# A change to a kernel

A Trainium2 kernel in Tile. Each change is traced through the code before it is run; then its result is given, and at the end why.

## The inputs

From the reference program:

~~~python
D_MODEL = 2048
BATCH = 1
SEQ = 256
DEPTH = 1
N_MIXERS = 3
HEAD_DIM = 64
N_HEADS = D_MODEL // HEAD_DIM
BRANCH = N_HEADS * HEAD_DIM
N_KV_A = N_HEADS // 8
KV_A = N_KV_A * HEAD_DIM
WINDOW = 128
BLOCK = 128
NORM_EPS = 1e-6
NEG = -1e30
A_COLS = BRANCH + 2 * KV_A + BRANCH
B_COLS = 4 * BRANCH
C_COLS = 4 * BRANCH + N_HEADS
HEAD_DIM_2 = 128
MOBA_HEADS = 8
MOBA_BLOCK = 256
MOBA_TOPK = 3
DSA_HEADS = 8
IDX_HEADS = 16
IDX_DIM = 64
DSA_TOPK_MAX = 256
D_FF = 4 * D_MODEL
ROPE_THETA = 10000.0
Q_CHUNK = 32
RMS_EPS = 1e-6
MOBA_W = MOBA_HEADS * HEAD_DIM_2
DSA_W = DSA_HEADS * HEAD_DIM_2
IN_SIZES = (3 * MOBA_W, 3 * DSA_W, IDX_HEADS * IDX_DIM, IDX_DIM, IDX_HEADS, D_MODEL, D_MODEL)
D_IN = 3 * MOBA_W + 3 * DSA_W + IDX_HEADS * IDX_DIM + IDX_DIM + IDX_HEADS + 2 * D_MODEL
_drawn_inputs = setup_inputs
def setup_inputs(seed=0):
    out = dict(first_inputs(seed))
    for name, value in second_inputs(seed + 1).items():
        if name != "x":
            out[name + "_2"] = value
    return out
def setup_inputs(seed=0):
    import zlib
    import numpy as np
    out = dict(_drawn_inputs(seed))
    spreads = {}
    factors = {'g_post': 2.715,
     'g_pre_mix_2': 2.948,
     'g_post_mix_2': 65.128,
     'g_pre_ffn_2': 69.134,
     'g_post_ffn_2': 120.921}
    for name, (base, spread) in spreads.items():
        noise = np.random.default_rng([zlib.crc32(name.encode()), seed]).standard_normal(out[name].shape)
        drawn = base * np.exp(spread * noise) if base else spread * noise
        out[name] = __import__('jax').numpy.asarray(drawn.astype(out[name].dtype))
    for name, factor in factors.items():
        out[name] = (out[name] * factor).astype(out[name].dtype)
    return out
~~~

## The kernel

This version passes the check below. Parts that the changes do not touch are left out, as marked.

~~~python
import contextlib
import math
import numpy as np
import concourse.bacc as bacc
import concourse.bass as bass
import concourse.tile as tile
from concourse import mybir
from concourse.bass_utils import run_bass_kernel_spmd
F32 = mybir.dt.float32
F32R = mybir.dt.float32r
AF = mybir.ActivationFunctionType
ALU = mybir.AluOpType
AX = mybir.AxisListType
PSUM = bass.MemoryType.PSUM
DRAM = bass.MemoryType.DRAM
T = 256
ADA_RATE = 0.32
GATE_RATE = 0.75
D = 2048
KT = D // 128
NEG = -1e30
SENT = -3e38
EPS = 1e-6
D_FF = 8192
FF_ROUND = 1024
N_ROUND = D_FF // FF_ROUND
SWA_SLOPES = [float(np.float32(2.0) ** np.float32(-8.0 * (i + 1) / 32)) for i in range(32)]
W2_UNITS = {"qi": [6144, 6656],
            "dsa": [(3072 + 512 * h, 4096 + 512 * h, 5120 + 512 * h) for h in range(2)],
            "moba": [(512 * h, 1024 + 512 * h, 2048 + 512 * h) for h in range(2)],
            "ga": [7248 + 512 * j for j in range(4)],
            "gb": [9296 + 512 * j for j in range(4)]}
def _build(nc, tc, I, OUT, top):
    def pool(es, name, bufs, **kw):
        return es.enter_context(tc.tile_pool(name=name, bufs=bufs, **kw))
    pc = pool(top, "pc", 1)
# ... lines 37 to 42 left out
    ptr = pool(top, "ptr", 3, space=PSUM)
    patt = pool(top, "patt", 1, space=PSUM)
    V, A, G, PE = nc.vector, nc.scalar, nc.gpsimd, nc.tensor
    def const(name, shape):
        t = pc.tile(shape, F32, name=name)
        nc.sync.dma_start(t, I[name])
        return t
    def bank(p, name):
        return p.tile([128, 512], F32, name=name)
    def half_tile(slot):
        return pht.tile([128, 2, 8, T], F32R, name=slot)
    def lhs(ht, hl, k, t):
        return ht[k // 8][:, hl, k % 8, t * 128:(t + 1) * 128]
    def split(src, shape, tag, pl):
        wh = pl.tile(shape, F32R, name="wh" + tag)
        wl = pl.tile(shape, F32R, name="wl" + tag)
        A.activation(wh, src, AF.Copy)
        V.tensor_tensor(wl, src, wh.bitcast(F32), op=ALU.subtract)
        return wh, wl
    def mm3(ps, ht, k, t, wh, wl, start, stop):
        PE.matmul(ps, lhs(ht, 0, k, t), wh, start=start, stop=False)
        PE.matmul(ps, lhs(ht, 0, k, t), wl, start=False, stop=False)
        PE.matmul(ps, lhs(ht, 1, k, t), wh, start=False, stop=stop)
    side, urgent = [], []
    def step(gens):
        while gens:
            try:
                next(gens[0])
                return
            except StopIteration:
                gens.pop(0)
    def drain(gens):
        while gens:
            step(gens)
    extra = []
    nsplit = [0]
    def split_pool():
        nsplit[0] += 1
        return extra[0] if extra and nsplit[0] % 9 >= 5 else psp
    def unit(w, u, ht, done, k0=0, nk=16, rate=0.0, lag=0, before=None, pace=0):
        ps = [bank(pacc, "acc") for _ in range(2)]
        parts = []
        due = 0.0
        nh = nk // 2
        def mms(t, n):
            wh, wl = parts[n]
            for kk in range(2):
                k = 2 * n + kk
                mm3(ps[t], ht, k0 + k, t, wh[:, kk], wl[:, kk], k == 0, k == nk - 1)
            if n == nh - 1:
                done(t, ps[t])
        for n in range(nh + lag):
            if n < nh:
                if n % 2 == 0:
                    if before:
                        before(n // 2)
                    rw = praw.tile([128, 4, 512], F32, name="rw")
                    src = w[u, n // 2].rearrange("p (k f) -> p k f", k=4)
                    if before and n == 0:
                        nc.sync.dma_start(rw[:, 0:2], src[:, 0:2])
                        nc.sync.dma_start(rw[:, 2:4], src[:, 2:4])
                    else:
                        nc.sync.dma_start(rw, src)
                parts.append(split(rw[:, 2 * (n % 2):2 * (n % 2) + 2], [128, 2, 512], "", split_pool()))
                mms(0, n)
            if n >= lag:
                mms(1, n - lag)
            for _ in range(pace):
                step(urgent)
            due += rate
            while due >= 1.0:
                step(side)
                due -= 1.0
    def evict_split(ht, k, t, src, n, scale=1.0):
        h = ht[k // 8]
        kk = k % 8
        oh = h[:, 0, kk:kk + n, t * 128:(t + 1) * 128]
        ol = h[:, 1, kk:kk + n, t * 128:(t + 1) * 128]
        A.activation(oh, src, AF.Copy, scale=scale)
        if scale == 1.0:
            V.tensor_tensor(ol, src, oh.bitcast(F32), op=ALU.subtract)
        else:
            V.scalar_tensor_tensor(ol, src, scale, oh.bitcast(F32), op0=ALU.mult, op1=ALU.subtract)
    def v3(ap, n=4):
        return ap.rearrange("p (k f) -> p k f", k=n)
    def to_operand(ht, k, t, nat, scale=1.0):
        tr = bank(ptr, "tr")
        for i in range(4):
            PE.transpose(tr[:, i * 128:(i + 1) * 128], nat[:, i * 128:(i + 1) * 128], ident)
        evict_split(ht, k, t, v3(tr), 4, scale)
    def rstd(ss, name):
        v = pst.tile([128, 1], F32, name=name + "v")
        r = pst.tile([128, 1], F32, name=name + "r")
        V.tensor_scalar(v, ss, 1.0 / D, EPS, op0=ALU.mult, op1=ALU.add)
        G.tensor_tensor(r, v, mhalf, op=ALU.pow)
        return r
    def scalar_of(src, c, name):
        o = pst.tile([128, 1], F32, name=name)
        V.tensor_scalar(o, src, c, None, op0=ALU.mult)
        return o
    mhalf = pc.tile([128, 1], F32, name="mhalf")
    V.memset(mhalf, -0.5)
    ones = pc.tile([128, 128], F32, name="ones")
    V.memset(ones, 1.0)
    gpre = const("gpre", [128, KT])
    P1 = contextlib.ExitStack()
    pada = pool(P1, "pada", 3)
    pa = pool(P1, "pa", 1)
    hA = [half_tile("A"), half_tile("B")]
    def load_xT(c):
        xr = pa.tile([128, 4, T], F32, name="xr", bufs=2)
        nc.sync.dma_start(xr, I["xT"][:, 4 * c:4 * c + 4])
        for i in range(4):
            k = 4 * c + i
            g = gpre[:, k:k + 1]
            oh = hA[k // 8][:, 0, k % 8]
            A.activation(oh, xr[:, i], AF.Copy, scale=g)
            V.scalar_tensor_tensor(hA[k // 8][:, 1, k % 8], xr[:, i], g, oh.bitcast(F32),
                                   op0=ALU.mult, op1=ALU.subtract)
    kv = [None, None]
    def keep(t, ps):
        kv[t] = ps
    unit(I["win1"], 0, hA, keep, before=load_xT)
    ident = const("ident", [128, 128])
    cT = const("cT", [128, KT])
    bT = const("bT", [128, 4, KT])
    gmixT = const("gmixT", [128, KT])
    gffnT = const("gffnT", [128, KT])
    distM = [const("dist0", [128, 128]), const("dist1", [128, 256])]
    causal = [const("caus0", [128, 128]), const("caus1", [128, 256])]
    sinkb = pc.tile([128, 32], F32, name="sinkb")
    nc.sync.dma_start(sinkb, I["sinks"][:].partition_broadcast(128))
    rope128 = const("rope128", [128, 2, 2, 64])
    rope64 = const("rope64", [128, 2, 2, 32])
    cs = pc.tile([128, KT], F32, name="cs")
    A.activation(cs, cT, AF.Tanh, scale=0.5)
    V.scalar_tensor_tensor(cs, cs, 1.0, cT, op0=ALU.add, op1=ALU.mult)
    V.tensor_scalar(cs, cs, 0.5, None, op0=ALU.mult)
    class AdaPool:
        def __init__(self, p):
            self.p = p
        def raw(self):
            return self.p.tile([128, 1024], F32, name="araw")
        def acc(self):
            return self.p.tile([128, 1024], F32, name="aacc", bufs=1)
        def row(self):
            return self.p.tile([128, 512], F32, name="arow", bufs=1)
    class AdaSlot:
        def __init__(self, slot):
            self.t = pht.tile([128, 4, 1024], F32, name=slot)
            self.n = 0
        def raw(self):
            self.n += 1
            return self.t[:, self.n % 3]
        def acc(self):
            return self.t[:, 3]
    ring = [AdaPool(pada)]
    def ada_sum(piece):
        acc = ring[0].acc()
        for k in range(KT):
            rw = ring[0].raw()
            nc.sync.dma_start(rw, I["wada"][piece, k])
            if k == 0:
                V.tensor_scalar(acc, rw, cs[:, k:k + 1], None, op0=ALU.mult)
            else:
                V.scalar_tensor_tensor(acc, rw, cs[:, k:k + 1], acc, op0=ALU.mult, op1=ALU.add)
            yield acc
    def ada_cols(first, p, out, which):
        for acc in ada_sum(first + p):
            yield
        ps = bank(ptr, "tr")
        for i in range(8):
            PE.matmul(ps[:, i:i + 1], acc[:, i * 128:(i + 1) * 128], ones[:, 0:1], start=True, stop=True)
        V.tensor_tensor(out[:, 8 * p:8 * p + 8], ps[:, 0:8], bT[:, which, 8 * p:8 * p + 8], op=ALU.add)
    def ada_rows(first, out, brow, grow):
        for p in range(2):
            for acc in ada_sum(first + p):
                yield
            for i in range(2):
                c0 = p * 1024 + i * 512
                br = ring[0].row()
                nc.sync.dma_start(br, brow[c0:c0 + 512].partition_broadcast(128))
                ps = bank(ptr, "tr")
                PE.matmul(ps, ones, acc[:, i * 512:(i + 1) * 512], start=True, stop=True)
                V.tensor_tensor(out[:, c0:c0 + 512], ps, br, op=ALU.add)
                gr = ring[0].row()
                nc.sync.dma_start(gr, grow[c0:c0 + 512].partition_broadcast(128))
                V.tensor_tensor(out[:, c0:c0 + 512], out[:, c0:c0 + 512], gr, op=ALU.mult)
    shT = [pc.tile([128, KT], F32, name=f"shT{i}") for i in range(2)]
    scT = [pc.tile([128, KT], F32, name=f"scT{i}") for i in range(2)]
    gains = [gmixT, gffnT]
    def ada_gain(i):
        V.scalar_tensor_tensor(scT[i], scT[i], 1.0, gains[i], op0=ALU.add, op1=ALU.mult)
        return
        yield
    side += [ada_cols(2, 0, scT[0], 1), ada_cols(2, 1, scT[0], 1), ada_gain(0), ada_cols(0, 0, shT[0], 0)]
    px = pool(P1, "px", 1)
    rr = []
    for t in range(2):
        ssx = pst.tile([128, 2], F32, name="ssx")
        for c in range(2):
            xs = px.tile([128, 1024], F32, name="xs")
            nc.sync.dma_start(xs, I["x"][t * 128:(t + 1) * 128, c * 1024:(c + 1) * 1024])
            A.activation(xs, xs, AF.Square, accum_out=ssx[:, c:c + 1])
        ss = pst.tile([128, 1], F32, name="ss")
        V.tensor_tensor(ss, ssx[:, 0:1], ssx[:, 1:2], op=ALU.add)
        r = rstd(ss, f"x{t}")
        rr.append((r, scalar_of(r, 0.125, f"xe{t}"), scalar_of(r, 0.5, f"xh{t}")))
    kTd = pa.tile([128, 4, T], F32, name="kTd")
    vn = pa.tile([128, 2, 256], F32, name="vn")
    for t in range(2):
        kn = pa.tile([128, 4, 2, 64], F32, name="kn")
# ... lines 255 to 257 left out
        tr = bank(ptr, "tr")
# ... lines 259 to 261 left out
    def swa_group(g, qTs, os):
        snk = sinkb[:, 8 * g:8 * g + 8]
        for t in range(2):
            nk = 128 * (t + 1)
            nb = t + 1
            mx = pst.tile([128, 8], F32, name="mx")
            den = pst.tile([128, 8], F32, name="den")
            es = pst.tile([128, 8], F32, name="es")
            po = bank(patt, "att")
            for hf in range(2):
                s = pa.tile([128, 4, 256], F32, name="s", bufs=2)
                sv = s[:, :, 0:nk]
                hs = slice(4 * hf, 4 * hf + 4)
                sps = [bank(ptr, "tr") for e in range(2)]
                for i in range(2):
                    for e in range(2):
                        PE.matmul(sps[e][:, i * nk:(i + 1) * nk], qTs[t][64 * e:64 * e + 64, 2 * hf + i],
                                  kTd[64 * e:64 * e + 64, g, 0:nk], start=True, stop=True)
                for i in range(2):
                    for e in range(2):
                        h = 2 * i + e
                        V.scalar_tensor_tensor(s[:, h, 0:nk], distM[t], -SWA_SLOPES[8 * g + 4 * hf + h],
                                               sps[e][:, i * nk:(i + 1) * nk], op0=ALU.mult, op1=ALU.add)
                yield
                V.tensor_reduce(mx[:, hs], sv, axis=AX.X, op=ALU.max)
                V.tensor_tensor(mx[:, hs], mx[:, hs], snk[:, hs], op=ALU.max)
                V.tensor_scalar(mx[:, hs], mx[:, hs], -1.0, None, op0=ALU.mult)
                for h in range(4):
                    hh = 4 * hf + h
                    A.activation(s[:, h, 0:nk], s[:, h, 0:nk], AF.Exp, bias=mx[:, hh:hh + 1],
                                 accum_out=den[:, hh:hh + 1])
                yield
                blocks = [(h, b) for h in range(4) for b in range(nb)]
                for b0 in range(0, len(blocks), 4):
                    tr = bank(ptr, "tr")
                    for i, (h, b) in enumerate(blocks[b0:b0 + 4]):
                        PE.transpose(tr[:, i * 128:(i + 1) * 128], s[:, h, b * 128:(b + 1) * 128], ident)
                    pT = pa.tile([128, 4, 128], F32, name="pT", bufs=2)
                    A.activation(pT, v3(tr), AF.Copy)
                    for i, (h, b) in enumerate(blocks[b0:b0 + 4]):
                        hh = 4 * hf + h
                        PE.matmul(po[:, hh * 64:(hh + 1) * 64], pT[:, i], vn[:, b, g * 64:(g + 1) * 64],
                                  start=b == 0, stop=b == nb - 1)
                    yield
            V.tensor_tensor(es, snk, mx, op=ALU.add)
            A.activation(es, es, AF.Exp)
            V.tensor_tensor(den, den, es, op=ALU.add)
            V.reciprocal(den, den)
            o = pa.tile([128, 512], F32, name="o", bufs=2)
            V.tensor_tensor(o.rearrange("p (h d) -> p h d", h=8), po.rearrange("p (h d) -> p h d", h=8),
                            den[:, :, None].to_broadcast([128, 8, 64]), op=ALU.mult)
            os.append(o)
            yield
    gA = [half_tile("C"), half_tile("D")]
    for g in range(4):
        qTs = [None, None]
        def q_done(t, ps):
            qn = pa.tile([128, 512], F32, name="qn", bufs=1)
            A.activation(qn, ps, AF.Copy, scale=rr[t][1])
            tr = bank(ptr, "tr")
            for p in range(4):
                PE.transpose(tr[:, p * 128:(p + 1) * 128], qn[:, p * 128:(p + 1) * 128], ident)
            qTs[t] = pa.tile([128, 4, 128], F32, name=f"qT{t}")
            A.activation(qTs[t], v3(tr), AF.Copy)
        unit(I["win1"], 1 + g, hA, q_done, rate=0.75)
        os = []
        urgent.append(swa_group(g, qTs, os))
        def z_done(t, ps):
            drain(urgent)
            tz = pa.tile([128, 512], F32, name="tz")
            A.activation(tz, ps, AF.Tanh, scale=rr[t][2])
            V.scalar_tensor_tensor(tz, tz, 1.0, os[t], op0=ALU.add, op1=ALU.mult)
            V.scalar_tensor_tensor(tz, ps, rr[t][2], tz, op0=ALU.mult, op1=ALU.mult)
            to_operand(gA, 4 * g, t, tz)
        unit(I["win1"], 5 + g, hA, z_done, rate=0.75, pace=2)
    drain(side)
    P1.close()
    def project_and_norm(es, w, ht, grow, xsrc, xdst, i, slots, first):
        with contextlib.ExitStack() as es:
            px = pool(es, "px", 1)
            yn = [px.tile([128, D], F32, name=f"yn{t}") for t in range(2)]
            ssy = [pst.tile([128, 4], F32, name=f"ssy{t}") for t in range(2)]
            out = [None, half_tile(slots[1])]
            if first:
                ring[0] = AdaSlot(slots[0])
                side.append(first)
            for j in range(4):
                if j == 3:
                    drain(side)
                    out[0] = half_tile(slots[0])
                    extra.append(spx)
                    nsplit[0] = -1
                def done(t, ps):
                    cc = slice(j * 512, (j + 1) * 512)
                    junk = pst.tile([128, 512], F32, name="junk", bufs=1)
                    A.activation(junk, ps, AF.Square, accum_out=ssy[t][:, j:j + 1])
                    if j == 3:
                        ss = pst.tile([128, 1], F32, name="ss")
                        V.tensor_reduce(ss, ssy[t], axis=AX.X, op=ALU.add)
                        r = rstd(ss, "y")
                    V.tensor_tensor(yn[t][:, cc], ps, grow[:, cc], op=ALU.mult)
                    if j == 3:
                        finish(t, r)
                def finish(t, r):
                    rows = slice(t * 128, (t + 1) * 128)
                    ss2 = pst.tile([128, 4], F32, name="ss2")
                    for c in range(4):
                        cc = slice(c * 512, (c + 1) * 512)
                        xp = px.tile([128, 512], F32, name="xp", bufs=4)
# ... lines 371 to 374 left out
                    ss = pst.tile([128, 1], F32, name="ss")
                    V.tensor_reduce(ss, ss2, axis=AX.X, op=ALU.add)
                    r = rstd(ss, "h")
                    dg = px.tile([128, 128], F32, name="diag")
                    A.activation(dg, ident, AF.Copy, scale=r)
                    for c in range(4):
# ... lines 381 to 383 left out
                        for k in range(4):
                            PE.matmul(tr[:, k * 128:(k + 1) * 128], xp[:, k * 128:(k + 1) * 128], dg,
                                      start=True, stop=True)
                        tmp = px.tile([128, 4, 128], F32, name="ntmp", bufs=1)
                        for k in range(4):
                            kk = 4 * c + k
                            src = tr[:, k * 128:(k + 1) * 128]
                            if k % 2:
                                V.tensor_scalar(tmp[:, k], src, scT[i][:, kk:kk + 1], shT[i][:, kk:kk + 1],
                                                op0=ALU.mult, op1=ALU.add)
                            else:
                                A.activation(tmp[:, k], src, AF.Identity, scale=scT[i][:, kk:kk + 1],
                                             bias=shT[i][:, kk:kk + 1])
                        evict_split(out, 4 * c, t, tmp, 4)
                xps = []
                unit(w, j, ht, done, lag=LAG if j == 3 else 0, rate=0.67 if first and j < 3 else 0.0)
        return out
    xsave = pdr.tile([T, D], F32, name="xsave")
    LAG = 7
    PX = contextlib.ExitStack()
    spx = pool(PX, "spx", 4, side="right")
    with contextlib.ExitStack() as P2:
        p2 = pool(P2, "p2", 1)
        grow = p2.tile([128, D], F32, name="gpost")
        nc.sync.dma_start(grow, I["gpost"][:].partition_broadcast(128))
        hT = project_and_norm(P2, I["wout1"], gA, grow, I["x"], xsave, 0, "AB", ada_cols(0, 1, shT[0], 0))
    def rope(pl, ps, t, tab, nh, half):
        c = tab[:, t, 0][:, None, :]
        sn = tab[:, t, 1][:, None, :]
        fa = pl.tile([128, 512], F32, name="ra", bufs=1)
        fb = pl.tile([128, 512], F32, name="rb", bufs=1)
        n = nh * 2 * half
        a = fa[:, 0:n].rearrange("p (h e d) -> p h e d", h=nh, e=2)
        b = fb[:, 0:n].rearrange("p (h e d) -> p h e d", h=nh, e=2)
        src = ps.rearrange("p (h e d) -> p h e d", h=nh, e=2)
        sh = [128, nh, half]
        for e in range(2):
            V.tensor_tensor(a[:, :, e], src[:, :, e], c.to_broadcast(sh), op=ALU.mult)
            V.tensor_tensor(b[:, :, e], src[:, :, 1 - e], sn.to_broadcast(sh), op=ALU.mult)
        V.tensor_tensor(a[:, :, 0], a[:, :, 0], b[:, :, 0], op=ALU.subtract)
        V.tensor_tensor(a[:, :, 1], a[:, :, 1], b[:, :, 1], op=ALU.add)
        return fa[:, 0:n]
    def transposed(out, nat):
        tr = bank(ptr, "tr")
        for p in range(4):
            PE.transpose(tr[:, p * 128:(p + 1) * 128], nat[:, p * 128:(p + 1) * 128], ident)
        A.activation(out, v3(tr), AF.Copy)
    def index_unit(j, lag):
        def done(t, ps):
            transposed(qiT[:, 4 * j:4 * j + 4, t * 128:(t + 1) * 128], rope(prp, ps, t, rope64, 8, 32))
        unit(I["win2"], j, hT, done, lag=lag)
    qiT = pht.tile([128, 8, T], F32, name="C")
    with contextlib.ExitStack() as PR:
# ... lines 437 to 441 left out
    PA = contextlib.ExitStack()
    ptz = pool(PA, "ptz", 2, side="right")
    ring[0] = AdaPool(pool(PA, "pada3", 3, side="right"))
    side += [ada_cols(8, 0, scT[1], 3), ada_cols(8, 1, scT[1], 3)]
    with contextlib.ExitStack() as P3a:
        prp = pool(P3a, "prp3", 1)
        pi = prp
        index_unit(1, 0)
        rw = praw.tile([128, KT, 80], F32, name="rw")
        nc.sync.dma_start(rw, I["wki"])
        ps = bank(pacc, "acc")
        for g in range(2):
            wkh, wkl = split(rw[:, 8 * g:8 * g + 8], [128, 8, 80], "", psp)
            for kk in range(8):
                k = 8 * g + kk
                xh, xl = (hT[g][:, e, kk] for e in range(2))
                PE.matmul(ps[0:80, 0:T], wkh[:, kk], xh, start=k == 0, stop=False)
                PE.matmul(ps[0:80, 0:T], wkh[:, kk], xl, start=False, stop=False)
                PE.matmul(ps[0:80, 0:T], wkl[:, kk], xh, start=False, stop=k == KT - 1)
        kw = pi.tile([80, T], F32, name="kw")
        A.activation(kw, ps[0:80, 0:T], AF.Copy)
        kiT = pi.tile([128, T], F32, name="kiT")
        wi = []
        for t in range(2):
# ... lines 466 to 468 left out
            kid = pi.tile([128, 2, 64], F32, name="kid")
            V.tensor_copy(kid, nat[:, None, :].to_broadcast([128, 2, 64]))
            w = pi.tile([128, 16], F32, name=f"wi{t}")
# ... lines 472 to 476 left out
        def index_mask(t):
            nk = 128 * (t + 1)
            hpb = 512 // nk
            sc = pi.tile([128, nk], F32, name=f"sc{t}")
            m = pi.tile([128, nk], F32, name=f"dm{t}")
            dmask.append(m)
            for b in range(8 // hpb):
# ... lines 484 to 489 left out
                for e in range(2):
                    rl = pi.tile([128, 512], F32, name="rl", bufs=2)
# ... lines 492 to 501 left out
            for i in range(8):
                m8 = pst.tile([128, 8], F32, name="m8")
# ... lines 504 to 511 left out
        SC = 128.0 ** -0.5
        pb = pool(P3a, "pb", 1)
        oT = [None, half_tile("D")]
        def attend(mask, qT, kT, vv, kt0):
            for t in range(2):
                nk = 128 * (t + 1)
                hpb = 512 // nk
                s = pb.tile([128, 4, 256], F32, name="s", bufs=2)
                sv = s[:, :, 0:nk]
                mx = pst.tile([128, 4], F32, name="mx4")
                den = pst.tile([128, 4], F32, name="den4")
# ... lines 523 to 544 left out
                for b0 in range(0, len(blocks), 4):
# ... lines 546 to 548 left out
                    pT = pb.tile([128, 4, 128], F32, name="pT", bufs=2)
# ... lines 550 to 557 left out
        def qkv(mask, us, kt0, rate):
            got = {}
            def done(n):
                def f(t, ps):
                    if t == 0:
                        if n == "q" and attending:
                            drain(urgent)
                        shape = [128, 2, 512] if n == "v" else [128, 4, T]
                        got[n] = pb.tile(shape, F32, name=n + "T", bufs=1 + (n == "k"))
                    if n == "v":
                        A.activation(got[n][:, t], ps, AF.Copy)
                    else:
                        transposed(got[n][:, :, t * 128:(t + 1) * 128], rope(prp, ps, t, rope128, 4, 64))
                return f
# ... lines 572 to 579 left out
        for hf in range(2):
            qkv(causal, [8 + 3 * hf + i for i in range(3)], 4 * hf, ADA_RATE)
        drain(side)
        def gate(u, rate, pace=0):
            th = [None, None]
            def done(t, ps):
                th[t] = ptz.tile([128, 512], F32, name=f"th{t}")
                A.activation(th[t], ps, AF.Tanh, scale=0.5)
            unit(I["win2"], u, hT, done, rate=rate, pace=pace)
            return th
        th = gate(14, 0.0, 2)
        drain(urgent)
    pgg = pool(P3, "pgg", 1)
    with contextlib.ExitStack() as P3b:
        pm = pool(P3b, "pm", 1)
        mix = [pm.tile([128, D], F32, name=f"mix{t}") for t in range(2)]
        gg1 = pgg.tile([128, D], F32, name="gg1")
        side.append(ada_rows(4, gg1, I["bgt1"], I["gpmix"]))
        side += [ada_cols(6, 0, shT[1], 2), ada_cols(6, 1, shT[1], 2), ada_gain(1)]
        for j in range(4):
            if j:
                th = gate(14 + j, GATE_RATE)
            unit(I["wmo"], j, oT,
                 lambda t, ps: V.scalar_tensor_tensor(mix[t][:, j * 512:(j + 1) * 512], th[t], 1.0, ps,
                                                      op0=ALU.add, op1=ALU.mult), 0, 8, rate=GATE_RATE)
        mT = [half_tile("C"), None]
        def dsa_out(j, th):
            def done(t, ps):
                m = mix[t][:, j * 512:(j + 1) * 512]
                V.scalar_tensor_tensor(th[t], th[t], 1.0, ps, op0=ALU.add, op1=ALU.mult)
                V.tensor_tensor(m, m, th[t], op=ALU.add)
                to_operand(mT, 4 * j, t, m, 0.5)
            unit(I["wdo"], j, oT, done, 8, 8, rate=GATE_RATE)
        for j in range(2):
            dsa_out(j, gate(18 + j, GATE_RATE))
        ths = [gate(20, GATE_RATE), gate(21, GATE_RATE)]
        mT[1] = half_tile("A")
        for j in range(2, 4):
            dsa_out(j, ths[j - 2])
        drain(side)
    PA.close()
    xsave2 = pdr.tile([T, D], F32, name="xsave2")
    PX = contextlib.ExitStack()
    spx = pool(PX, "spx4", 4, side="right")
    hF = project_and_norm(P3, I["wo"], mT, gg1, xsave, xsave2, 1, "BD", None)
    def ff1_unit(fT, r, j, lag, rate):
        def done(t, ps):
            rl = pft.tile([128, 512], F32, name="rl")
            A.activation(rl, ps, AF.Relu)
            V.scalar_tensor_tensor(rl, ps, 0.0, rl, op0=ALU.max, op1=ALU.mult)
            to_operand(fT, 4 * j, t, rl)
        unit(I["wf1"], 2 * r + j, hF, done, rate=rate, lag=lag)
    fT0 = [half_tile("A")]
    with contextlib.ExitStack() as PF:
# ... lines 634 to 638 left out
    with contextlib.ExitStack() as P5:
        pf = pool(P5, "pf", 1)
        pft = pool(P5, "pft", 2)
        ring[0] = AdaPool(pool(P5, "pada5", 3))
        gg2 = pf.tile([128, D], F32, name="gg2")
        side.append(ada_rows(10, gg2, I["bgt2"], I["gpffn"]))
        facc = [pf.tile([128, D], F32, name=f"facc{t}") for t in range(2)]
        xn = [pf.tile([128, D], F32, name=f"xf{t}") for t in range(2)]
        ssf = [pst.tile([128, 4], F32, name=f"ssf{t}") for t in range(2)]
        def ff1(r):
            fT = [half_tile("AC"[r % 2])] if r else fT0
            for j in range(r == 0, 2):
                ff1_unit(fT, r, j, 0, 0.5)
            return fT
        def ff2(r, fT):
            for j in range(4):
                def done(t, ps):
                    o = facc[t][:, j * 512:(j + 1) * 512]
                    if r == 0:
                        V.tensor_copy(o, ps)
                    else:
                        V.tensor_tensor(o, ps, o, op=ALU.add)
                    if r < N_ROUND - 1:
                        return
                    junk = pst.tile([128, 512], F32, name="junk", bufs=1)
                    A.activation(junk, o, AF.Square, accum_out=ssf[t][:, j:j + 1])
                    if j == 3:
                        ss = pst.tile([128, 1], F32, name="ss")
                        V.tensor_reduce(ss, ssf[t], axis=AX.X, op=ALU.add)
                        rs = rstd(ss, "y")
                    V.tensor_tensor(o, o, gg2[:, j * 512:(j + 1) * 512], op=ALU.mult)
                    if j == 3:
                        output(t, rs)
                unit(I["wf2"], 4 * r + j, fT, done, 0, 8, rate=0.5, lag=3 if r == N_ROUND - 1 and j == 3 else 0)
        def output(t, r):
            for c in range(4):
                cc = slice(c * 512, (c + 1) * 512)
                V.scalar_tensor_tensor(xn[t][:, cc], facc[t][:, cc], r, xn[t][:, cc], op0=ALU.mult, op1=ALU.add)
                nc.sync.dma_start(OUT[t * 128:(t + 1) * 128, cc], xn[t][:, cc])
# ... lines 678 to 685 left out
        ff2(N_ROUND - 1, prev)
def _tiles(w, cols):
    k = w.shape[0]
    out = np.empty((len(cols), k // 512, 128, 2048), np.float32)
    for u, c in enumerate(cols):
        out[u] = w[:, c:c + 512].reshape(k // 512, 4, 128, 512).transpose(0, 2, 1, 3).reshape(k // 512, 128, 2048)
    return out
def _columns(v, n=KT):
    return np.ascontiguousarray(v.reshape(n, 128).T)
def _layout(x, g_pre, g_post, w_in_a, w_out_a, sinks_a, c_2, w_ada_2, b_ada_2, g_pre_mix_2, g_post_mix_2,
            w_in_2, w_moba_out_2, w_dsa_out_2, w_o_2, g_pre_ffn_2, g_post_ffn_2, w_ff1_2, w_ff2_2):
    f = np.float32
    every = list(range(0, D, 512))
    a = {}
    xs = np.asarray(x)[0]
    a["x"] = np.ascontiguousarray(xs)
    a["xT"] = np.ascontiguousarray(xs.T.reshape(KT, 128, T).transpose(1, 0, 2))
    a["gpre"] = _columns(g_pre[0])
    a["gpost"] = g_post[0]
    a["win1"] = _tiles(w_in_a[0], [2048] + every + [2560 + c for c in every])
    a["wout1"] = _tiles(w_out_a[0], every)
    a["sinks"] = sinks_a[0]
    a["cT"] = _columns(c_2[0])
    wada = w_ada_2[0].reshape(KT, 128, 12, 1024)
    a["wada"] = np.ascontiguousarray(wada.transpose(2, 0, 1, 3))
    b = b_ada_2[0].reshape(6, D)
    a["bT"] = np.ascontiguousarray(np.stack([_columns(b[i]) for i in (0, 1, 3, 4)], axis=1))
    a["bgt1"] = b[2]
    a["bgt2"] = b[5]
    a["gmixT"] = _columns(g_pre_mix_2[0])
    a["gffnT"] = _columns(g_pre_ffn_2[0])
    a["gpmix"] = g_post_mix_2[0]
    a["gpffn"] = g_post_ffn_2[0]
    w2 = w_in_2[0]
    cols = list(W2_UNITS["qi"])
    for n in ("dsa", "moba"):
        for u in W2_UNITS[n]:
            cols += list(u)
    cols += W2_UNITS["ga"] + W2_UNITS["gb"]
    a["win2"] = _tiles(w2, cols)
    a["wki"] = np.ascontiguousarray(w2[:, 7168:7248].reshape(KT, 128, 80).transpose(1, 0, 2))
    a["wmo"] = _tiles(w_moba_out_2[0], every)
    a["wdo"] = _tiles(w_dsa_out_2[0], every)
    a["wo"] = _tiles(w_o_2[0], every)
    a["wf1"] = _tiles(w_ff1_2[0], list(range(0, D_FF, 512)))
    w = w_ff2_2[0]
    a["wf2"] = np.concatenate([_tiles(w[r * FF_ROUND:(r + 1) * FF_ROUND], every) for r in range(N_ROUND)])
    a["ident"] = np.eye(128, dtype=f)
    qi = np.arange(128)[:, None]
    kj = np.arange(256)[None, :]
    d1 = (qi + 128 - kj).astype(f)
    bad = f(1e33)
    d1 = np.where((d1 >= 0) & (d1 < 128), d1, bad)
    a["dist1"] = d1.astype(f)
    a["dist0"] = np.ascontiguousarray(d1[:, 128:]).astype(f)
    a["caus0"] = np.where(kj[:, :128] <= qi, 0.0, NEG).astype(f)
    a["caus1"] = np.where(kj <= qi + 128, 0.0, NEG).astype(f)
    for dim in (128, 64):
        half = dim // 2
        inv = np.power(f(10000.0), -np.arange(half, dtype=f) / f(half)).astype(f)
        ang = np.arange(T, dtype=f)[:, None] * inv[None, :]
        tab = np.stack([np.cos(ang), np.sin(ang)], axis=1).astype(f)
        a[f"rope{dim}"] = np.ascontiguousarray(tab.reshape(2, 128, 2, half).transpose(1, 0, 2, 3))
    return {n: np.ascontiguousarray(v) for n, v in a.items()}
_USED = ["x", "g_pre", "g_post", "w_in_a", "w_out_a", "sinks_a", "c_2", "w_ada_2", "b_ada_2", "g_pre_mix_2",
         "g_post_mix_2", "w_in_2", "w_moba_out_2", "w_dsa_out_2", "w_o_2", "g_pre_ffn_2", "g_post_ffn_2",
         "w_ff1_2", "w_ff2_2"]
def kernel(**inputs):
    a = _layout(**{n: np.asarray(inputs[n]) for n in _USED})
    nc = bacc.Bacc("TRN2", target_bir_lowering=False, num_devices=1)
    arrays, I = {}, {}
    for n, v in a.items():
        arrays["in_" + n] = v
        I[n] = nc.dram_tensor("in_" + n, v.shape, mybir.dt.from_np(v.dtype), kind="ExternalInput").ap()
    out = nc.dram_tensor("out_0", (T, D), F32, kind="ExternalOutput").ap()
# ... lines 761 to 766 left out
~~~

## The check

Each version is built for the chip and then run in the instruction-level simulator with its race detector on. The run must end, and the outputs must be finite and agree with the reference within bounds. A version can fail by a data race, a semaphore race, a deadlock, NaN or inf, wrong values, a read of memory that it has not written, or a refusal by the build. The simulator fills memory that was never written with NaN and refuses most reads of bytes that still belong to an earlier tile. Tile gives a tile its slot at its first write; tiles of one tag take their slots in the order in which the code first writes them, while other ready work may be reordered; a deadlock over slots is found when the kernel is built.

## Change 1, to the kernel above

~~~diff
--- before.py
+++ after.py
@@ -14,6 +14,7 @@
 PSUM = bass.MemoryType.PSUM
 DRAM = bass.MemoryType.DRAM
 T = 256
+ADA1_RATE = 0.86
 ADA_RATE = 0.32
 GATE_RATE = 0.75
 D = 2048
@@ -63,7 +64,7 @@
         PE.matmul(ps, lhs(ht, 0, k, t), wh, start=start, stop=False)
         PE.matmul(ps, lhs(ht, 0, k, t), wl, start=False, stop=False)
         PE.matmul(ps, lhs(ht, 1, k, t), wh, start=False, stop=stop)
-    side, urgent = [], []
+    side, urgent, later = [], [], []
     def step(gens):
         while gens:
             try:
@@ -71,6 +72,9 @@
                 return
             except StopIteration:
                 gens.pop(0)
+    def flush():
+        while later:
+            later.pop(0)()
     def drain(gens):
         while gens:
             step(gens)
@@ -92,21 +96,24 @@
             if n == nh - 1:
                 done(t, ps[t])
         for n in range(nh + lag):
+            due_now, later[:] = later[:], []
             if n < nh:
+                use = before(n) if before else None
                 if n % 2 == 0:
-                    if before:
-                        before(n // 2)
                     rw = praw.tile([128, 4, 512], F32, name="rw")
                     src = w[u, n // 2].rearrange("p (k f) -> p k f", k=4)
-                    if before and n == 0:
-                        nc.sync.dma_start(rw[:, 0:2], src[:, 0:2])
-                        nc.sync.dma_start(rw[:, 2:4], src[:, 2:4])
-                    else:
+                    if not before:
                         nc.sync.dma_start(rw, src)
-                parts.append(split(rw[:, 2 * (n % 2):2 * (n % 2) + 2], [128, 2, 512], "", split_pool()))
+                hh = slice(2 * (n % 2), 2 * (n % 2) + 2)
+                if before:
+                    nc.sync.dma_start(rw[:, hh], src[:, hh])
+                    use()
+                parts.append(split(rw[:, hh], [128, 2, 512], "", split_pool()))
                 mms(0, n)
             if n >= lag:
                 mms(1, n - lag)
+            for f in due_now:
+                f()
             for _ in range(pace):
                 step(urgent)
             due += rate
@@ -144,36 +151,42 @@
     V.memset(mhalf, -0.5)
     ones = pc.tile([128, 128], F32, name="ones")
     V.memset(ones, 1.0)
+    warm = pc.tile([128, 1], F32, name="warm")
+    A.activation(warm, ones[:, 0:1], AF.Tanh)
     gpre = const("gpre", [128, KT])
     P1 = contextlib.ExitStack()
     pada = pool(P1, "pada", 3)
     pa = pool(P1, "pa", 1)
     hA = [half_tile("A"), half_tile("B")]
-    def load_xT(c):
-        xr = pa.tile([128, 4, T], F32, name="xr", bufs=2)
-        nc.sync.dma_start(xr, I["xT"][:, 4 * c:4 * c + 4])
-        for i in range(4):
-            k = 4 * c + i
-            g = gpre[:, k:k + 1]
-            oh = hA[k // 8][:, 0, k % 8]
-            A.activation(oh, xr[:, i], AF.Copy, scale=g)
-            V.scalar_tensor_tensor(hA[k // 8][:, 1, k % 8], xr[:, i], g, oh.bitcast(F32),
-                                   op0=ALU.mult, op1=ALU.subtract)
+    def load_xT(n):
+        xr = pa.tile([128, 2, T], F32, name="xr", bufs=4)
+        nc.sync.dma_start(xr, I["xT"][:, 2 * n:2 * n + 2])
+        def use():
+            for i in range(2):
+                k = 2 * n + i
+                g = gpre[:, k:k + 1]
+                oh = hA[k // 8][:, 0, k % 8]
+                A.activation(oh, xr[:, i], AF.Copy, scale=g)
+                V.scalar_tensor_tensor(hA[k // 8][:, 1, k % 8], xr[:, i], g, oh.bitcast(F32),
+                                       op0=ALU.mult, op1=ALU.subtract)
+        return use
     kv = [None, None]
     def keep(t, ps):
         kv[t] = ps
     unit(I["win1"], 0, hA, keep, before=load_xT)
-    ident = const("ident", [128, 128])
-    cT = const("cT", [128, KT])
-    bT = const("bT", [128, 4, KT])
-    gmixT = const("gmixT", [128, KT])
-    gffnT = const("gffnT", [128, KT])
-    distM = [const("dist0", [128, 128]), const("dist1", [128, 256])]
-    causal = [const("caus0", [128, 128]), const("caus1", [128, 256])]
+    first = const("first", [128, 624])
+    second = pc.tile([128, 768], F32, name="second")
+    ident = first[:, 0:128]
+    distM = [first[:, 128:256], first[:, 256:512]]
+    cT = first[:, 512:528]
+    bT = first[:, 528:592].rearrange("p (i k) -> p i k", i=4)
+    gmixT = first[:, 592:608]
+    gffnT = first[:, 608:624]
+    causal = [second[:, 0:128], second[:, 128:384]]
+    rope128 = second[:, 384:640].rearrange("p (t e d) -> p t e d", t=2, e=2)
+    rope64 = second[:, 640:768].rearrange("p (t e d) -> p t e d", t=2, e=2)
     sinkb = pc.tile([128, 32], F32, name="sinkb")
     nc.sync.dma_start(sinkb, I["sinks"][:].partition_broadcast(128))
-    rope128 = const("rope128", [128, 2, 2, 64])
-    rope64 = const("rope64", [128, 2, 2, 32])
     cs = pc.tile([128, KT], F32, name="cs")
     A.activation(cs, cT, AF.Tanh, scale=0.5)
     V.scalar_tensor_tensor(cs, cs, 1.0, cT, op0=ALU.add, op1=ALU.mult)
@@ -207,13 +220,27 @@
             else:
                 V.scalar_tensor_tensor(acc, rw, cs[:, k:k + 1], acc, op0=ALU.mult, op1=ALU.add)
             yield acc
-    def ada_cols(first, p, out, which):
-        for acc in ada_sum(first + p):
+    cols = [pc.tile([128, 2, 2 * KT], F32, name=f"cols{i}") for i in range(2)]
+    scT = [pc.tile([128, KT], F32, name=f"scT{i}") for i in range(2)]
+    shT = [c[:, 0, KT:] for c in cols]
+    gains = [gmixT, gffnT]
+    def ada_cols(i, half, first, last):
+        cb, th = ring[0].acc(), ring[0].raw()
+        nc.sync.dma_start(cb, I["crow"][half * 1024:(half + 1) * 1024].partition_broadcast(128))
+        A.activation(th, cb, AF.Tanh, scale=0.5)
+        V.scalar_tensor_tensor(cb, th, 1.0, cb, op0=ALU.add, op1=ALU.mult)
+        for b in range(first, last):
+            rw = ring[0].raw()
+            nc.sync.dma_start(rw, I["wadaT"][i, half, b])
+            V.scalar_tensor_tensor(rw, rw, 0.5, cb, op0=ALU.mult, op1=ALU.mult, accum_out=cols[i][:, half, b:b + 1])
             yield
-        ps = bank(ptr, "tr")
-        for i in range(8):
-            PE.matmul(ps[:, i:i + 1], acc[:, i * 128:(i + 1) * 128], ones[:, 0:1], start=True, stop=True)
-        V.tensor_tensor(out[:, 8 * p:8 * p + 8], ps[:, 0:8], bT[:, which, 8 * p:8 * p + 8], op=ALU.add)
+    def ada_mod(i):
+        c = cols[i][:, 0]
+        V.tensor_tensor(c, c, cols[i][:, 1], op=ALU.add)
+        V.tensor_tensor(c, c, bT[:, 2 * i:2 * i + 2].rearrange("p i k -> p (i k)"), op=ALU.add)
+        V.scalar_tensor_tensor(scT[i], c[:, 0:KT], 1.0, gains[i], op0=ALU.add, op1=ALU.mult)
+        return
+        yield
     def ada_rows(first, out, brow, grow):
         for p in range(2):
             for acc in ada_sum(first + p):
@@ -228,14 +255,7 @@
                 gr = ring[0].row()
                 nc.sync.dma_start(gr, grow[c0:c0 + 512].partition_broadcast(128))
                 V.tensor_tensor(out[:, c0:c0 + 512], out[:, c0:c0 + 512], gr, op=ALU.mult)
-    shT = [pc.tile([128, KT], F32, name=f"shT{i}") for i in range(2)]
-    scT = [pc.tile([128, KT], F32, name=f"scT{i}") for i in range(2)]
-    gains = [gmixT, gffnT]
-    def ada_gain(i):
-        V.scalar_tensor_tensor(scT[i], scT[i], 1.0, gains[i], op0=ALU.add, op1=ALU.mult)
-        return
-        yield
-    side += [ada_cols(2, 0, scT[0], 1), ada_cols(2, 1, scT[0], 1), ada_gain(0), ada_cols(0, 0, shT[0], 0)]
+    side += [ada_cols(0, 0, 0, 32), ada_cols(0, 1, 0, 16)]
     px = pool(P1, "px", 1)
     rr = []
     for t in range(2):
@@ -323,17 +343,17 @@
                 PE.transpose(tr[:, p * 128:(p + 1) * 128], qn[:, p * 128:(p + 1) * 128], ident)
             qTs[t] = pa.tile([128, 4, 128], F32, name=f"qT{t}")
             A.activation(qTs[t], v3(tr), AF.Copy)
-        unit(I["win1"], 1 + g, hA, q_done, rate=0.75)
+        unit(I["win1"], 1 + g, hA, q_done, rate=ADA1_RATE if g else 0.0)
         os = []
         urgent.append(swa_group(g, qTs, os))
         def z_done(t, ps):
             drain(urgent)
-            tz = pa.tile([128, 512], F32, name="tz")
+            tz = pa.tile([128, 512], F32, name="tz", bufs=2)
             A.activation(tz, ps, AF.Tanh, scale=rr[t][2])
             V.scalar_tensor_tensor(tz, tz, 1.0, os[t], op0=ALU.add, op1=ALU.mult)
             V.scalar_tensor_tensor(tz, ps, rr[t][2], tz, op0=ALU.mult, op1=ALU.mult)
-            to_operand(gA, 4 * g, t, tz)
-        unit(I["win1"], 5 + g, hA, z_done, rate=0.75, pace=2)
+            later.append(lambda g=g: to_operand(gA, 4 * g, t, tz))
+        unit(I["win1"], 5 + g, hA, z_done, rate=ADA1_RATE, pace=2)
     drain(side)
     P1.close()
     def project_and_norm(es, w, ht, grow, xsrc, xdst, i, slots, first):
@@ -344,7 +364,7 @@
             out = [None, half_tile(slots[1])]
             if first:
                 ring[0] = AdaSlot(slots[0])
-                side.append(first)
+                side.extend(first)
             for j in range(4):
                 if j == 3:
                     drain(side)
@@ -398,6 +418,7 @@
                 xps = []
                 unit(w, j, ht, done, lag=LAG if j == 3 else 0, rate=0.67 if first and j < 3 else 0.0)
         return out
+    nc.sync.dma_start(second, I["second"])
     xsave = pdr.tile([T, D], F32, name="xsave")
     LAG = 7
     PX = contextlib.ExitStack()
@@ -406,7 +427,7 @@
         p2 = pool(P2, "p2", 1)
         grow = p2.tile([128, D], F32, name="gpost")
         nc.sync.dma_start(grow, I["gpost"][:].partition_broadcast(128))
-        hT = project_and_norm(P2, I["wout1"], gA, grow, I["x"], xsave, 0, "AB", ada_cols(0, 1, shT[0], 0))
+        hT = project_and_norm(P2, I["wout1"], gA, grow, I["x"], xsave, 0, "AB", [ada_cols(0, 1, 16, 32), ada_mod(0)])
     def rope(pl, ps, t, tab, nh, half):
         c = tab[:, t, 0][:, None, :]
         sn = tab[:, t, 1][:, None, :]
@@ -442,7 +463,7 @@
     PA = contextlib.ExitStack()
     ptz = pool(PA, "ptz", 2, side="right")
     ring[0] = AdaPool(pool(PA, "pada3", 3, side="right"))
-    side += [ada_cols(8, 0, scT[1], 3), ada_cols(8, 1, scT[1], 3)]
+    side.append(ada_cols(1, 0, 0, 32))
     with contextlib.ExitStack() as P3a:
         prp = pool(P3a, "prp3", 1)
         pi = prp
@@ -594,8 +615,7 @@
         pm = pool(P3b, "pm", 1)
         mix = [pm.tile([128, D], F32, name=f"mix{t}") for t in range(2)]
         gg1 = pgg.tile([128, D], F32, name="gg1")
-        side.append(ada_rows(4, gg1, I["bgt1"], I["gpmix"]))
-        side += [ada_cols(6, 0, shT[1], 2), ada_cols(6, 1, shT[1], 2), ada_gain(1)]
+        side += [ada_rows(0, gg1, I["bgt1"], I["gpmix"]), ada_cols(1, 1, 0, 32), ada_mod(1)]
         for j in range(4):
             if j:
                 th = gate(14 + j, GATE_RATE)
@@ -608,7 +628,7 @@
                 m = mix[t][:, j * 512:(j + 1) * 512]
                 V.scalar_tensor_tensor(th[t], th[t], 1.0, ps, op0=ALU.add, op1=ALU.mult)
                 V.tensor_tensor(m, m, th[t], op=ALU.add)
-                to_operand(mT, 4 * j, t, m, 0.5)
+                later.append(lambda: to_operand(mT, 4 * j, t, m, 0.5))
             unit(I["wdo"], j, oT, done, 8, 8, rate=GATE_RATE)
         for j in range(2):
             dsa_out(j, gate(18 + j, GATE_RATE))
@@ -627,7 +647,7 @@
             rl = pft.tile([128, 512], F32, name="rl")
             A.activation(rl, ps, AF.Relu)
             V.scalar_tensor_tensor(rl, ps, 0.0, rl, op0=ALU.max, op1=ALU.mult)
-            to_operand(fT, 4 * j, t, rl)
+            later.append(lambda: to_operand(fT, 4 * j, t, rl))
         unit(I["wf1"], 2 * r + j, hF, done, rate=rate, lag=lag)
     fT0 = [half_tile("A")]
     with contextlib.ExitStack() as PF:
@@ -641,7 +661,7 @@
         pft = pool(P5, "pft", 2)
         ring[0] = AdaPool(pool(P5, "pada5", 3))
         gg2 = pf.tile([128, D], F32, name="gg2")
-        side.append(ada_rows(10, gg2, I["bgt2"], I["gpffn"]))
+        side.append(ada_rows(2, gg2, I["bgt2"], I["gpffn"]))
         facc = [pf.tile([128, D], F32, name=f"facc{t}") for t in range(2)]
         xn = [pf.tile([128, D], F32, name=f"xf{t}") for t in range(2)]
         ssf = [pst.tile([128, 4], F32, name=f"ssf{t}") for t in range(2)]
@@ -705,15 +725,15 @@
     a["win1"] = _tiles(w_in_a[0], [2048] + every + [2560 + c for c in every])
     a["wout1"] = _tiles(w_out_a[0], every)
     a["sinks"] = sinks_a[0]
-    a["cT"] = _columns(c_2[0])
-    wada = w_ada_2[0].reshape(KT, 128, 12, 1024)
-    a["wada"] = np.ascontiguousarray(wada.transpose(2, 0, 1, 3))
+    wada = w_ada_2[0].reshape(D, 6, D)
+    a["wada"] = np.stack([wada[:, i].reshape(KT, 128, 2, 1024)[:, :, p] for i in (2, 5) for p in range(2)])
+    a["wadaT"] = np.stack([np.concatenate([wada[:, i].T.reshape(KT, 128, 2, 1024).transpose(2, 0, 1, 3)
+                                           for i in pair], axis=1) for pair in ((1, 0), (4, 3))])
+    a["crow"] = c_2[0]
     b = b_ada_2[0].reshape(6, D)
-    a["bT"] = np.ascontiguousarray(np.stack([_columns(b[i]) for i in (0, 1, 3, 4)], axis=1))
+    bT = [_columns(b[i]) for i in (1, 0, 4, 3)]
     a["bgt1"] = b[2]
     a["bgt2"] = b[5]
-    a["gmixT"] = _columns(g_pre_mix_2[0])
-    a["gffnT"] = _columns(g_pre_ffn_2[0])
     a["gpmix"] = g_post_mix_2[0]
     a["gpffn"] = g_post_ffn_2[0]
     w2 = w_in_2[0]
@@ -730,22 +750,22 @@
     a["wf1"] = _tiles(w_ff1_2[0], list(range(0, D_FF, 512)))
     w = w_ff2_2[0]
     a["wf2"] = np.concatenate([_tiles(w[r * FF_ROUND:(r + 1) * FF_ROUND], every) for r in range(N_ROUND)])
-    a["ident"] = np.eye(128, dtype=f)
     qi = np.arange(128)[:, None]
     kj = np.arange(256)[None, :]
     d1 = (qi + 128 - kj).astype(f)
     bad = f(1e33)
     d1 = np.where((d1 >= 0) & (d1 < 128), d1, bad)
-    a["dist1"] = d1.astype(f)
-    a["dist0"] = np.ascontiguousarray(d1[:, 128:]).astype(f)
-    a["caus0"] = np.where(kj[:, :128] <= qi, 0.0, NEG).astype(f)
-    a["caus1"] = np.where(kj <= qi + 128, 0.0, NEG).astype(f)
+    d1 = d1.astype(f)
+    a["first"] = np.concatenate([np.eye(128, dtype=f), d1[:, 128:], d1, _columns(c_2[0])] + bT +
+                                [_columns(g_pre_mix_2[0]), _columns(g_pre_ffn_2[0])], axis=1)
+    second = [np.where(kj[:, :128] <= qi, 0.0, NEG).astype(f), np.where(kj <= qi + 128, 0.0, NEG).astype(f)]
     for dim in (128, 64):
         half = dim // 2
         inv = np.power(f(10000.0), -np.arange(half, dtype=f) / f(half)).astype(f)
         ang = np.arange(T, dtype=f)[:, None] * inv[None, :]
         tab = np.stack([np.cos(ang), np.sin(ang)], axis=1).astype(f)
-        a[f"rope{dim}"] = np.ascontiguousarray(tab.reshape(2, 128, 2, half).transpose(1, 0, 2, 3))
+        second.append(tab.reshape(2, 128, 2, half).transpose(1, 0, 2, 3).reshape(128, 4 * half))
+    a["second"] = np.concatenate(second, axis=1)
     return {n: np.ascontiguousarray(v) for n, v in a.items()}
 _USED = ["x", "g_pre", "g_post", "w_in_a", "w_out_a", "sinks_a", "c_2", "w_ada_2", "b_ada_2", "g_pre_mix_2",
          "g_post_mix_2", "w_in_2", "w_moba_out_2", "w_dsa_out_2", "w_o_2", "g_pre_ffn_2", "g_post_ffn_2",
~~~

### Trace

1. Hunks in order.
- `ADA1_RATE = 0.86`: side-step rate.
- New list `later`; new helper `flush()`.
- `unit`: takes `due_now` from `later` at the top of each trip and runs it after the matmuls; `before(n)` is called every trip; `rw` is loaded in halves when `before` is set.
- `warm` tile and a Tanh; `load_xT` becomes [128,2,T], tag `xr`, bufs 4, and returns `use`.
- Constants packed into `first` [128,624] and `second` [128,768].
- `ada_cols` rewritten with `cols[i]` [128,2,32], `accum_out`, tags `aacc` and `araw`; `ada_mod` replaces `ada_gain`.
- New `side` list for phase 1.
- `z_done`: `tz` bufs 2; `to_operand(gA, ...)` deferred into `later`.
- `side.extend(first)`; DMA of `second`; new `first` list; `side` lists for i = 1; `ada_rows` pieces 0 and 2.
- `dsa_out` and `ff1_unit`: `to_operand` deferred.
- Layout: `wada`, `wadaT`, `crow`, `bT` order (1,0,4,3), `first`, `second`.

2. When do deferred calls run? `done` fires inside `mms` at `n == nh - 1`. With `lag=0` that is the last trip, and `due_now, later[:] = later[:], []` has already been taken at its top. The two lambdas therefore stay in `later` until trip 0 of the next `unit`, where `for f in due_now: f()` comes after `mms(0, 0)` and `mms(1, 0)`. The diff defines `flush` and adds no call to it. The left-out lines are unchanged, and `flush` did not exist before, so they cannot call it.

3. Phase 1, g = 0..2. The z unit for g leaves two lambdas. The next unit is the q unit of g+1, which reads `hA`, and it runs them in trip 0. `g=g` binds the group; `t` and `tz` are locals of each `z_done` call. The two `tz` tiles are live together and `bufs=2` gives two slots. These trips close cleanly.

4. Phase 1, g = 3. After `unit(I["win1"], 8, hA, z_done, ...)` come `drain(side)` and `P1.close()`. `drain` steps generators only, so `later` still holds `to_operand(gA, 12, 0, tz)` and `to_operand(gA, 12, 1, tz)`. `tz` comes from `pa = pool(P1, "pa", 1)`, which `P1.close()` exits. The next unit is `unit(w, 0, ht, done, ...)` in `project_and_norm`, with `ht = gA`. Its trip 0 reads k = 0, 1 of `gA[0]`, written during the g = 1 q unit. The lambdas write k = 12..15, first read at trip n = 6, so the order on `gA` holds. The lambdas, however, trace `PE.transpose(tr[...], nat[:, i*128:(i+1)*128], ident)` with `nat = tz`, a tile of a closed pool. By then `spx`, `p2` (`grow`), `px` (`yn`) have been opened, and `grow` has been written by DMA. The read of `tz` is traced on every schedule after its pool has been exited. Whether the builder rejects the access or lets the simulator see bytes given to another tile, the Trainium skill does not say. The access is outside the tile's lifetime in either case.

5. `dsa_out`. j = 0: the lambda is run by trip 0 of `gate(19)`; j = 1 by `gate(20)`; both write `mT[0]` (k 0..7). `mT[1] = half_tile("A")` is set before j = 2. j = 2's lambdas run in `dsa_out(3)`, writing k 8..11. j = 3's lambdas remain through `drain(side)` and the exit of `P3b`, which closes `pm`, the pool of `mix`. They run in trip 0 of the `wo` unit and read `m = mix[t][...]` after the pool's end: the same fault as step 4, met later.

6. `ff1_unit`. `ff1(r)` runs j = 0, 1; j = 1 writes k = 4..7 of `fT`. The loop over rounds is left out. If `ff2(r, fT)` follows directly, its trip 0 reads k = 0, 1, the lambdas then write k = 4..7, and trip 2 reads them: ordered. `rl` has `pft` with 2 buffers for two live tiles. The block `PF` builds `fT0` in left-out lines; its `pft` is not printed, so no claim is made on it.

7. `load_xT`. Trip n loads `xT[:, 2n:2n+2]` and writes `hA` k = 2n, 2n+1, exactly the k that `mms(0, n)` reads. n = 0 gives k 0, 1; n = 7 gives k 14, 15. On odd n, `rw` and `src` remain from trip n-1 and `hh` = 2:4 is loaded before `split`. `use()` precedes the matmuls. Space of `xr`: 4 × 2 KiB, equal to the former 2 × 4 KiB.

8. Packed constants. `first`: 128 + 128 + 256 + 16 + 64 + 16 + 16 = 624, slices at 0, 128, 256, 512, 528, 592, 608 agree with the concatenation order. `second`: 128 + 256 + 256 + 128 = 768, matching. The DMA of `second` is traced before `project_and_norm`, and `causal` and `rope*` are first read after it. `first` is loaded before `cT` is read for `cs`.

9. `ada_cols` values. `wada[:, i].T` is [out, in]; reshaped to (KT,128,2,1024) and transposed to [half, b, p, 1024]; the pair is joined on b, giving 32 blocks: scale (1 or 4) in 0..15, shift (0 or 3) in 16..31. `cb = (tanh(c/2) + 1) * c`, times 0.5, is silu(c). `ada_mod` adds the halves and `bT[:, 2i:2i+2]`, ordered scale then shift. `scT` uses columns 0:16 and `shT` is 16:32. For i = 0, half 0 gets b 0..31, half 1 gets 0..16 then 16..32, all before `ada_mod(0)`, drained at j == 3 ahead of `finish`. `ada_rows(0)` reads chunk 2 and `ada_rows(2)` chunk 5, as before. How `accum_out` reduces on this instruction is not stated in the Trainium skill; any error there would show only at the final comparison.

10. Slots in `ada_cols`. `aacc` has one buffer; the second generator's `cb` is written after the first generator's last read, in trace order, with no cycle. `th` takes one `araw` slot and is released after the `scalar_tensor_tensor`. Under `AdaSlot`, `th` is slice 1, `cb` slice 3, and `rw` cycles through 2, 0, 1 of one tile, tracked by access history. `warm` reads `ones` after its memset.

11. Growth in `pc` and `pa` is about 2 KiB for `tz` plus small tiles; the pools left out prevent a total.

12. Weighing. The first fault is step 4: with no `flush()` before `P1.close()`, the transposes of `tz` for g = 3 are traced after pool `pa` has closed. It is certain and arises while the kernel is traced, ahead of the twin fault on `mix` in step 5. Two forms are open: a refusal at build for use of a released tile, or a stale read in the simulator. Since the pool exit precedes the access in the traced program itself, the forecast is a refusal by the build, with a read of another tile's bytes as the second possibility.

Verdict before the run: the build refuses it (chance of passing: 10 in 100).

### Result

The version passed the check.

## Why change 1 passed

A near version read memory that it had not written, or went out of bounds:

~~~text
RuntimeError: Attempt to read data for sbuf tensor C_357 (id: 68) accessed memory that's uninitialized
~~~

From that version to this one:

~~~diff
--- before.py
+++ after.py
@@ -353,5 +353,5 @@
             V.scalar_tensor_tensor(tz, tz, 1.0, os[t], op0=ALU.add, op1=ALU.mult)
             V.scalar_tensor_tensor(tz, ps, rr[t][2], tz, op0=ALU.mult, op1=ALU.mult)
-            later.append(lambda: to_operand(gA, 4 * g, t, tz))
+            later.append(lambda g=g: to_operand(gA, 4 * g, t, tz))
         unit(I["win1"], 5 + g, hA, z_done, rate=ADA1_RATE, pace=2)
     drain(side)
~~~

The riskiest place is the deferral into `later`. Each `z_done` lambda runs in trip 0 of the next `unit`, after `for g in range(4)` has advanced or, for group 3, ended. `lambda g=g` fixes the group at append time, so the groups write k 0..3, 4..7, 8..11 and 12..15 of `gA`. This rule comes from the code: a closure reads `g` when it is called.

Without the default, the lambdas of groups 0, 1 and 2 see g = 1, 2 and 3, and those of group 3 see 3 again. Blocks 4..7 and 8..11 are written once, 12..15 twice, and 0..3 never. `gA[0]` is `half_tile("C")`, and trip 0 of the `wout1` unit reads its k 0 and 1. That fits the uninitialized read of `C_357`; the message names no reader, so these matmuls are the likely one. In `dsa_out` and `ff1_unit`, `j` is a parameter and is already bound.

The reads of `tz` after `P1.close()` and of `mix` after `P3b` ends stand in the passing version, and neither the build nor the simulator refused them. Tile schedules after the whole trace and releases a tile after all of its accessors, which likely covers these late reads. A run on the chip: not run.

The trace in hindsight. Step 4 went wrong: "The access is outside the tile's lifetime in either case." It assumed that leaving a pool's context ends the life of its tiles at that point of the trace. No printed line ties a tile's release to `P1.close()`. The check states that a slot is given at the first write, which points to lifetimes set by accesses. Step 4 had already closed the data order on `gA`, with k 12 first read at trip 6. Step 12 then called the fault "certain". Step 5's twin fault on `mix` is also in the passing version and did not fail.

Step 3 noted "`g=g` binds the group" correctly but did not rank it as the main risk. Step 6 is inexact: `range(r == 0, 2)` runs only j = 1 for r = 0.

To carry over. When a call is deferred into a list that a later loop trip runs, check that each captured loop variable is bound at append time and list the blocks written before the first read. A read traced after a Tile pool's context has closed is not by itself grounds for forecasting a refusal.
